# A change to a kernel

A Trainium2 kernel in raw Bass. Each change is traced through the code before it is run; then its result is given, and at the end why.

## The inputs

From the reference program:

~~~python
D_MODEL = 1024
BATCH = 1
SEQ = 512
DEPTH = 2
GRID_W = 64
CTX_LEN = 256
FOUR_GROUPS = 4
FOUR_GC = D_MODEL // 8
FOUR_WIDTH = FOUR_GROUPS * FOUR_GC
NA_HEADS = 8
NA_HEAD_DIM = D_MODEL // 16
NA_WIDTH = NA_HEADS * NA_HEAD_DIM
NA_WIN_ROWS = 8
NA_WIN_COLS = 16
POOL_SIZES = (2, 4, 8, 16)
POOL_GC = D_MODEL // len(POOL_SIZES)
MLP_HIDDEN = 4 * D_MODEL
N_MOD = 6
RMS_EPS = 1e-6
N_EVEN = (DEPTH + 1) // 2
N_ODD = DEPTH // 2
DEPTH_2 = 1
ATTN_HEAD_DIM = 64
ATTN_Q_HEADS = 16
ATTN_KV_HEADS = 2
ATTN_GROUP = ATTN_Q_HEADS // ATTN_KV_HEADS
ATTN_WIDTH = ATTN_Q_HEADS * ATTN_HEAD_DIM
ATTN_KV_WIDTH = ATTN_KV_HEADS * ATTN_HEAD_DIM
WINDOW = 128
ATTN_BLOCK = 128
HGRN_EXPAND = 128
HGRN_HEADS = D_MODEL // HGRN_EXPAND
HGRN_K = HGRN_EXPAND
HGRN_V = D_MODEL // HGRN_HEADS
HGRN_KEY_WIDTH = HGRN_HEADS * HGRN_K
HGRN_WIDTH = HGRN_HEADS * HGRN_V
CHUNK = 64
FFN_HIDDEN = -(-(8 * D_MODEL) // (3 * 256)) * 256
EPS = 1e-6
NEG_INF = -1e30
IN_WIDTH = sum(IN_SPLITS)
def setup_inputs(seed=0):
    out = dict(first_inputs(seed))
    for name, value in second_inputs(seed + 1).items():
        if name != "x":
            out[name + "_2"] = value
    return out
def setup_inputs(seed=0):
    import zlib
    import numpy as np
    out = dict(_drawn_inputs(seed))
    spreads = {}
    factors = {'norm1_g': 5.946,
     'q_norm_g': 8.0,
     'k_norm_g': 8.0,
     'rpb': 8.0,
     'norm_mix_g_2': 4.952,
     'b_in_2': 8.0,
     'attn_sinks_2': 58.927,
     'hgrn_lb_logits_2': 8.0,
     'hgrn_norm_g_2': 8.0,
     'norm_ffn_g_2': 3.247}
    for name, (base, spread) in spreads.items():
        noise = np.random.default_rng([zlib.crc32(name.encode()), seed]).standard_normal(out[name].shape)
        drawn = base * np.exp(spread * noise) if base else spread * noise
        out[name] = __import__('jax').numpy.asarray(drawn.astype(out[name].dtype))
    for name, factor in factors.items():
        out[name] = (out[name] * factor).astype(out[name].dtype)
    return out
~~~

## The kernel

This version passes the check below. Parts that the changes do not touch are left out, as marked.

~~~python
from contextlib import ExitStack
import numpy as np
import concourse.bass as bass
from concourse import mybir
F32 = mybir.dt.float32
F32R = mybir.dt.float32r
ALU = mybir.AluOpType
ACT = mybir.ActivationFunctionType
AX_X = mybir.AxisListType.X
P = 128
D = 1024
KC = D // P
S = 512
# ... lines 14 to 18 left out
KB = 1024
# ... lines 20 to 25 left out
FG = 4
RAW = 4
PLAN = [("v", 2), ("k", 2), ("q", 2), ("f", 2), ("wout", 4), ("mlp0", 32), ("pool", 4), ("mlp1", 32),
# ... lines 29 to 32 left out
    _at += _n
BLOCKS = _at
NORM = {"x": 0, "ctx": 1, "mlp0": 2, "pool": 3, "mlp1": 4, "mix2": 5, "ffn": 6, "final": 7}
H_FROM = {"mlp0": FIRST["wout"], "pool": FIRST["mlp0"] + 28, "mix2": FIRST["mlp1"] + 28,
          "ffn": FIRST["wout2"], "final": FIRST["ffn"] + 30}
# ... lines 38 to 44 stand in the diff
HG_HEADS = 8
def build_program(nc, t):
    es = ExitStack()
    with es:
        def sem(name):
            return es.enter_context(nc.semaphore(name))
        base = 16512
        def at(name, shape, dt, offset):
            return nc.alloc_sbuf_tensor_at(name, shape, dt, offset=base + offset)
        o = 0
        h = at("h", [P, KC, S], F32, o); o += 16 * KB
        uh = at("uh", [P, KC, S], F32R, o); o += 16 * KB
        ul = at("ul", [P, KC, S], F32R, o); o += 16 * KB
# ... lines 58 to 63 left out
        A = o
        o += 92 * KB
        con = at("con", [P, C_END + 3], F32, o); o += 1568
        vec = at("vec", [P, V_END + 5], F32, o); o += 640
        bmod = at("bmod", [P, 96], F32, o); o += 384
        modc = at("modc", [P, 96], F32, o); o += 384
# ... lines 70 to 75 left out
        rc = at("rc", [P, 2, 4], F32, o); o += 32
# ... lines 77 to 92 left out
        w4 = at("w4", [P, FG, P], F32, A + 61 * KB)
# ... lines 94 to 97 left out
        ff = at("ff", [P, FG, 2, S // 2], F32, A + 72 * KB)
        sc = at("sc", [P, 3, 2, S], F32, A + 68 * KB)
        pT = at("pT", [P, 2, 2, S], F32, A + 80 * KB)
        sq = at("sq", [P, 2, S], F32, A + 80 * KB)
        tt = at("tt", [P, 2, S], F32, A + 84 * KB)
        ysb = at("ysb", [P, 2, 4, P], F32, A + 80 * KB)
        cw = at("cw", [P, FG, 2 * P], F32, A + 84 * KB)
        sqs0 = at("sqs0", [P, S], F32, A + 88 * KB)
# ... lines 106 to 111 stand in the diff
        ml = at("ml", [P, KC, S], F32R, A + 48 * KB)
        rsb = at("rsb", [P, S], F32, A + 78 * KB)
        ccol = at("ccol", [P, 2], F32, A + 77 * KB)
        r1 = at("r1", [P, 2, S], F32, A + 64 * KB)
        v1 = at("v1", [P, 2, S], F32, A + 68 * KB)
        band = at("band", [P, 3, FG, 144], F32, A)
        zt = at("zt", [P, FG, 4, BC], F32, A + 16 * KB)
# ... lines 119 to 154 left out
        bank = [nc.alloc_psum_tensor(f"bank{i}", [P, S], F32) for i in range(8)]
# ... lines 156 to 162 left out
        macc, mcol_full, mcol_used = sem("macc"), sem("mcol_full"), sem("mcol_used")
# ... lines 164 to 166 left out
        sq_summed, sq_ready, sq_added, sum_full, root_ready, rstd_ready, rms_full = (
            sem("sq_summed"), sem("sq_ready"), sem("sq_added"), sem("sum_full"), sem("root_ready"), sem("rstd_ready"), sem("rms_full"))
# ... lines 169 to 183 left out
        pt_full, pt_copied, o_full, o_hi, o_lo = sem("pt_full"), sem("pt_copied"), sem("o_full"), sem("o_hi"), sem("o_lo")
# ... lines 185 to 209 left out
        ident = con[:, C_ID:C_ID + P]
        ones_h = con[:, C_ONH:C_ONH + P]
        ones_v = con[:, C_ONV:C_ONV + P]
        sel = con[:, C_SEL:C_SEL + 2]
        one_col = con[:, C_ONE:C_ONE + 1]
        eps_col = con[:, C_EPS:C_EPS + 1]
# ... lines 216 to 218 left out
        def mod(layer, j, k):
            return modc[:, 48 * layer + 8 * j + k:48 * layer + 8 * j + k + 1]
# ... lines 221 to 226 left out
        def chunks_of(b, per=0):
# ... lines 228 to 252 left out
        def added(name):
            return 6 * (NORM[name] - 2 - (NORM[name] > NORM["mlp1"]))
        def norm_sqs(name):
            return sqs0 if name == "ctx" else sqs1
        def norm_banks(name):
            return bank[6], bank[7]
# ... lines 259 to 262 left out
        def mod_bank(p):
            return bank[0] if MOD_EARLY <= 2 * p < MOD_MID else bank[7]
        def mod_part(m):
            if MOD_EARLY <= m < MOD_MID:
# ... lines 267 to 270 left out
        def plain_gain(name, k):
# ... lines 272 to 274 left out
            return vec[:, c:c + 1]
        def h_wait(eng, name, k):
# ... lines 277 to 282 left out
            if name == "mlp1":
# ... lines 284 to 302 left out
        def _(sp):
# ... lines 304 to 308 left out
            def load_mod(m, q=0, per=0):
                if m < 2 and not per:
                    sp.wait_ge(mod0_full, 8)
                else:
                    mod_summed(sp, m - 2, q, per)
                if m == MOD_EARLY:
                    wait_block(sp, 7)
                sp.dma_start(mod_part(m), t["w_modr"][count(m, q, per)]).then_inc(mraw_full[m % 2], 16)
            sp.dma_start(craw[:], t["c_cols"]).then_inc(c_in, 16)
            sp.dma_start(con[:, 0:C_END], t["consts"]).then_inc(const_in, 16)
            sp.dma_start(vec[:, 0:V_END], t["vecs"]).then_inc(const_in, 16)
# ... lines 320 to 331 left out
            for b in range(8):
                if 4 <= b + 2 <= 8:
                    load(b + 2, t["w_in"][b + 2] if b < 6 else t["w_out"][0])
                if 2 * b < MOD_EARLY:
                    load_mod(2 * b)
                    load_mod(2 * b + 1)
# ... lines 338 to 345 left out
                if b == 5:
# ... lines 347 to 349 left out
                    mod_summed(sp, MOD_EARLY - 1)
# ... lines 351 to 355 left out
            for m in range(MOD_EARLY, MOD_MID):
                load_mod(m)
            sp.wait_ge(y_full, FG)
# ... lines 359 to 362 left out
            for m in range(MOD_MID, MOD0):
                load_mod(m)
            m0 = FIRST["mlp0"]
            with sp.Fori(0, 4) as q:
                for j in range(8):
# ... lines 368 to 375 stand in the diff
                if g == 0:
                    wait_block(sp, FIRST["pool"] - 1)
                    sp.dma_start(band[:], t["band"]).then_inc(band_in, 16)
            b0 = FIRST["mlp1"]
# ... lines 380 to 414 left out
        def _(act):
# ... lines 416 to 431 left out
            def squares(name, src, ks, n=S):
                i = NORM[name]
                for k in ks:
# ... lines 435 to 437 left out
                    elif i:
                        act.wait_ge(sum_full, i)
                    act.activation(sq[:, k % 2, 0:n], src[:, k, :], ACT.Square).then_inc(sq_ready, 1)
            def plain_highs(name, ks):
                for k in ks:
# ... lines 443 to 445 left out
                    act.activation(plain(name)[0][:, k, :], h[:, k, :], ACT.Identity, scale=plain_gain(name, k)).then_inc(xhi_ready, 1)
            def statistics(name, ks):
                for k in ks:
                    squares(name, h, (k,))
                    if name in EARLY:
                        plain_highs(name, (k,))
# ... lines 452 to 458 stand in the diff
                    if beside is not None and k in (2, 3):
                        split(beside, part=k - 2)
                    if between is not None and k == 6:
                        between()
# ... lines 463 to 467 left out
                    else:
                        ins = act.activation(hi[:, k, :], tt[:, k % 2, 0:n], ACT.Identity, bias=shift(k))
# ... lines 470 to 473 left out
            for k in range(KC):
                h_wait(act, "x", k)
                act.activation(sqx[:, k, :], h[:, k, :], ACT.Square).then_inc(sq_ready, 1)
# ... lines 477 to 481 left out
            def squares_ctx(ks):
                for k in ks:
                    h_wait(act, "ctx", k)
                    act.activation(sqc[:, k, :], ctxT[:, k, :], ACT.Square).then_inc(sq_ready, 1)
            rows_out(0)
            for k in range(KC):
                act.wait_ge(t_ready, k + 1)
                act.activation(uh[:, k, :], tt[:, k % 2, :], ACT.Identity, bias=mx[:, k, 0, 0:1]).then_inc(uhi_ready, 1)
# ... lines 490 to 499 left out
            def hn_square(i):
# ... lines 501 to 503 left out
                act.activation(sq[:, i % 2], hn_place(i)[0], ACT.Square).then_inc(hsq_ready, 1)
            def hn_root(i):
# ... lines 506 to 508 left out
                if HN[i][0] == "q":
                    act.activation(tt[:, i % 2], bank[6][:], ACT.Sqrt, bias=epsq_col, scale=float(DH)).then_inc(hroot_ready, 1)
                else:
                    act.activation(tt[:, i % 2], bank[6][:], ACT.Sqrt, bias=eps_col).then_inc(hroot_ready, 1)
            for b in range(8):
# ... lines 514 to 521 left out
                for half in range(2):
# ... lines 523 to 530 left out
                        act.wait_ge(bank_full[bi], used(b) + 1)
                        act.activation(vnat[:, 2 * half:2 * half + 2, BC * b:BC * b + BC],
                                       bank[bi][:].rearrange("p (a n) -> p a n", a=2), ACT.Copy).then_inc(bank_free[bi], 1)
                    if b >= 6:
                        act.wait_ge(bank_full[bi], used(b) + 1)
# ... lines 536 to 546 stand in the diff
                for e in range(2):
                    x = sc[:, i % 3, e, :]
                    act.wait_ge(smax, 2 * i + e + 1)
                    act.activation(x, x, ACT.Exp, scale=-1.0, bias=stat[:, 3 + 10 * (i % 2), e:e + 1],
                                   accum_out=stat[:, 7 + 10 * (i % 2), e:e + 1]).then_inc(p_exp, 1)
# ... lines 552 to 557 left out
            def o_high(hp):
                act.wait_ge(o_full, 4 * hp + 4)
                if hp == 0:
                    mod_summed(act, MOD_MID - 1)
                act.activation(uh[:, 4 + hp, :].rearrange("p (r w c) -> p w r c", r=ROWS, c=QC),
# ... lines 563 to 579 left out
            def mlp(layer, after):
                b0 = FIRST[f"mlp{layer}"]
                def group(q, last=False, first=False):
                    for j in range(8):
                        for half in range(2 if j < 4 else 0):
                            bi, m = bank_of(b0 + j, half), 2 * j + half
                            if first and j == 0:
# ... lines 587 to 589 left out
                                act.activation(r1[:, m % 2], tt[:, half], ACT.Relu, bias=ccol[:, half:half + 1]).then_inc(first_done, 1)
# ... lines 591 to 596 left out
                        if last and j >= 4:
                            if j < 7 or after not in EARLY:
                                statistics(after, (2 * (j - 4), 2 * (j - 4) + 1))
                            else:
                                statistics(after, (6,))
                                split(b0 + 33)
                                statistics(after, (7,))
# ... lines 604 to 608 left out
                root(after)
                if layer == 0:
                    split(b0 + 33)
            highs("mlp0", lambda k: mod(0, 3, k), uh)
# ... lines 613 to 620 left out
            highs("pool", lambda k: mod(1, 0, k), uh, between=lambda: pool_out(0))
            for g in range(1, FG):
                pool_out(g)
            for k in range(KC):
                h_wait(act, "mlp1", k)
                act.wait_ge(sum_full, NORM["mlp1"]) if k < 2 else act.wait_ge(sq_summed, k - 1)
                act.activation(sq[:, k % 2], h[:, k, :], ACT.Square).then_inc(sq_ready, 1)
            root("mlp1")
            highs("mlp1", lambda k: mod(1, 3, k), uh)
            mlp(1, "mix2")
            highs("mix2", None, uh)
# ... lines 632 to 634 left out
            for j in range(5):
                for half in range(2 if j < 4 else 1):
                    bi = bank_of(b0 + j, half)
                    out, col = (aqT[:, 2 * j + half, :], V_BQ + 2 * j + half) if j < 4 else (akT[:], V_BK)
                    if j == 0:
                        act.wait_ge(bank_free[bi], used(b0) + 1)
                        act.activation(out, tt[:, half], ACT.Identity, bias=vec[:, col:col + 1]).then_inc(first_done, 1)
                        continue
                    act.wait_ge(bank_full[bi], used(b0 + j) + 1)
                    act.activation(out, bank[bi][:], ACT.Identity, bias=vec[:, col:col + 1]).then_inc(bank_free[bi], 1)
                if j:
                    split(b0 + j + 2)
            def exp2(i):
# ... lines 648 to 651 left out
                for e in range(2):
                    act.wait_ge(smax2, 2 * i + e + 1)
                    act.activation(pn2[:, i % 2, e, 0:w + 1], sc2[:, i % 2, e, 0:w + 1], ACT.Exp, scale=-1.0, bias=stat[:, 3 + 10 * (i % 2), e:e + 1],
# ... lines 655 to 682 left out
            def gate_b(g):
                b = FIRST["gb"] + g
                for half in range(2):
                    bi, m = bank_of(b, half), 2 * g + half
                    act.wait_ge(bank_full[bi], used(b) + 1)
                    act.activation(GB_GATE[g][:, half], bank[bi][:], ACT.Sigmoid, bias=vec[:, V_BGB + m:V_BGB + m + 1]).then_inc(bank_free[bi], 1)
            def head_exps(n):
                act.wait_ge(diff_ready, 2 * n + 1)
                act.activation(ex[:, 1], ex[:, 0], ACT.Exp, scale=-1.0).then_inc(ex_done, 1)
# ... lines 692 to 698 left out
            def head_gate(n):
# ... lines 700 to 703 left out
                act.activation(hg[:, n % 2], bank[bank_of(b, half)][:], ACT.Sigmoid, bias=vec[:, V_BHG + n:V_BHG + n + 1]).then_inc(bank_free[bank_of(b, half)], 1)
            def head_q(n):
# ... lines 706 to 709 left out
                act.activation(sgm[:], bank[bank_of(b, 0)][:], ACT.Sigmoid, bias=vec[:, V_BHQ + n:V_BHQ + n + 1]).then_inc(q_sig, 1)
# ... lines 711 to 715 left out
            def head_f(n):
# ... lines 717 to 721 left out
                act.activation(lf[:], bank[bi][:], ACT.Sigmoid, bias=vec[:, V_BHF + n:V_BHF + n + 1]).then_inc(f_sig, 1)
                if n >= 2:
                    act.wait_ge(kr_done, n - 1)
                act.activation(hk[:, n % 2], bank[bi][:], ACT.Sigmoid, bias=lbs[:, 2, n:n + 1], scale=-1.0).then_inc(bank_free[bi], 1)
# ... lines 726 to 733 left out
            def head_root(n):
# ... lines 735 to 737 left out
                act.activation(ort[:], bank[4][:], ACT.Sqrt, bias=eps_col).then_inc(oroot_ready, 1)
# ... lines 739 to 774 left out
            for k in range(KC):
# ... lines 776 to 778 left out
                act.activation(uh[:, k, :], merged[:, k, :], ACT.Copy).then_inc(m_hi, 1)
# ... lines 780 to 787 left out
            highs("ffn", None, uh)
# ... lines 789 to 811 left out
        def _(pool):
# ... lines 813 to 818 left out
            def add_squares(name, ks, n=S):
                i, sqs = NORM[name], norm_sqs(name)
                for k in ks:
                    if k == 0:
                        continue
                    pool.wait_ge(sq_ready, 8 * i + k + 1)
                    if k == 1:
                        if i:
                            pool.wait_ge(sum_full, i)
                        pool.tensor_tensor(sqs[:, 0:n], sq[:, 0, 0:n], sq[:, 1, 0:n], ALU.add).then_inc(sq_added, 1)
                    else:
                        pool.wait_ge(sq_added, added(name) + k - 1)
                        pool.tensor_tensor(sqs[:, 0:n], sqs[:, 0:n], sq[:, k % 2, 0:n], ALU.add).then_inc(sq_added, 1)
            split(0)
            split(1)
            for k in range(1, KC):
                pool.wait_ge(sq_ready, KC + k + 1)
# ... lines 836 to 874 left out
            def mlp(layer, after):
                def group(q, last=False):
                    for j in range(8):
                        split(FIRST[f"mlp{layer}"] + j + 1, q, 8)
                        if last and j > 4:
                            add_squares(after, (2 * (j - 5), 2 * (j - 5) + 1))
# ... lines 881 to 883 left out
                add_squares(after, (6,))
# ... lines 885 to 909 left out
        def _(pe):
# ... lines 911 to 914 left out
            def product(b, xh, xl, q=0, per=0, nk=KC, ready=None, after=None):
                pe.wait_ge(split_lo, count(b, q, per) + 1)
                order = [(k, half) for k in range(nk) for half in range(2)] if ready else [(k, half) for half in range(2) for k in range(nk)]
                for k, half in order:
                    bi = bank_of(b, half)
                    if k == 0 and (per or b >= 2):
                        pe.wait_ge(bank_free[bi], used(b, q, per))
                    if ready and not half:
                        ready(k)
                    w = slice(P * half, P * half + P)
                    last = passes(bank[bi][:], wh[:, b % 2, k, w], wl[:, b % 2, k, w], xh[:, k, :], xl[:, k, :], k == 0, k == nk - 1)
                    if k == nk - 1:
                        last.then_inc(bank_full[bi], 1)
                        if after:
                            after(half)
            def normed(name):
                return lambda k: pe.wait_ge(ulo_ready, 8 * NORM[name] + k + 1)
            def product_by_token(b, first=0, nk=KC, ready=None):
                pe.wait_ge(split_lo, b + 1)
                for half in range(2):
# ... lines 935 to 937 left out
                    for a in range(2):
                        tok = slice(P * (2 * half + a), P * (2 * half + a) + P)
                        for k in range(nk):
                            if ready and half == 0 and a == 0:
                                ready(first + k)
                            last = passes(bank[bi][:, BC * a:BC * a + BC], uh[:, first + k, tok], ul[:, first + k, tok], wh[:, b % 2, k, :], wl[:, b % 2, k, :], k == 0, k == nk - 1)
                    last.then_inc(bank_full[bi], 1)
# ... lines 945 to 959 stand in the diff
                        pe.matmul(sums_[:, a:a + 1], norm_sqs(name)[:, P * a:P * a + P], ones_v[:, 0:1], start=(a == 0), stop=False, skip_group_check=True)
                    pe.wait_ge(sq_ready, 8 * i + 8)
                    for a in range(n // P):
                        last = pe.matmul(sums_[:, a:a + 1], sq[:, 1, P * a:P * a + P], ones_v[:, 0:1], start=False, stop=(a == n // P - 1), skip_group_check=True)
                last.then_inc(sum_full, 1)
            def norm_spread(name, n=S):
# ... lines 966 to 972 stand in the diff
                if name not in ("x", "ctx"):
                    keep_clock(2)
                norm_spread(name, n)
                if name not in ("x", "ctx"):
                    keep_clock(8)
            def first_product(name, b):
                def ready(k):
# ... lines 980 to 984 left out
                product(b, *plain(name), ready=ready)
            def mod_columns(p, q=0, per=0):
                if per or p:
                    pe.wait_ge(mcol_used, p + per // 2 * q if per else p)
                mod_summed(pe, 2 * p + 1, q, per)
                for a in range(4):
                    last = pe.matmul(mod_bank(p)[:, a:a + 1], acc[:, p % 2, P * a:P * a + P], one_col, start=True, stop=True)
                last.then_inc(mcol_full, 1)
            pe.wait_ge(const_in, 48)
            pe.wait_ge(csil_ready, 1)
            def sum_x():
                pe.wait_ge(x_added, KC - 1)
                for a in range(S // P):
                    last = pe.matmul(bank[6][:, a:a + 1], sqx[:, KC - 1, P * a:P * a + P], ones_v[:, 0:1], start=(a == 0), stop=(a == S // P - 1), skip_group_check=True)
                last.then_inc(sum_full, 1)
            def sum_ctx():
                pe.wait_ge(c_added, KC - 1)
                for a in range(L // P):
                    last = pe.matmul(bank[6][:, a:a + 1], sqc[:, KC - 1, P * a:P * a + P], ones_v[:, 0:1], start=(a == 0), stop=(a == L // P - 1), skip_group_check=True)
# ... lines 1004 to 1017 left out
            def chunk_products(b, k):
# ... lines 1019 to 1021 left out
                for half in range(2):
                    bi = bank_of(b, half)
                    for a in range(2):
                        tok = slice(P * (2 * half + a), P * (2 * half + a) + P)
                        out, wh_, wl_ = bank[bi][:, BC * a:BC * a + BC], wh[:, b, k, :], wl[:, b, k, :]
                        pe.matmul(out, uh[:, k, tok], wh_, start=(k == 0 and a == 0), stop=False, skip_group_check=True)
                        pe.matmul(out, uh[:, k, tok], wl_, start=False, stop=False, skip_group_check=True)
                        last = pe.matmul(out, ul[:, k, tok], wh_, start=False, stop=(k == KC - 1 and a == 1), skip_group_check=True)
                    if k == KC - 1:
                        last.then_inc(bank_full[bi], 1)
            def head_sum(i):
# ... lines 1033 to 1035 left out
                pe.matmul(bank[6][:], ones_h, sq[:, i % 2], start=True, stop=True).then_inc(hsum_full, 1)
# ... lines 1037 to 1067 left out
            def beside(b):
                def after(half):
                    if (b, half) in HN_AFTER:
                        head_sum(HN_AFTER[b, half])
                    if (b, half) in MOD_AT:
                        mod_columns(MOD_AT[b, half])
                return after
# ... lines 1075 to 1080 left out
            mod_columns(0)
            for b in range(2, 8):
# ... lines 1083 to 1091 left out
                product(b, uh, ul, after=beside(b))
            pe.wait_ge(w4_in, 32)
            pe.wait_ge(ctx_free, 4)
            for g in range(FG):
# ... lines 1096 to 1099 left out
            def fourier_y(g):
                if g == 0:
# ... lines 1102 to 1105 left out
                    pe.wait_ge(mcol_used, MOD_EARLY // 2)
# ... lines 1107 to 1126 left out
            fourier_y(0)
            for g in range(FG):
                if g < FG - 1:
                    fourier_y(g + 1)
# ... lines 1131 to 1137 stand in the diff
                if i == 0:
                    pe.wait_ge(four_lo, 4)
                    for n in range(len(HN)):
                        hn_wait_done(pe, n)
                elif i == 1:
                    pe.wait_ge(mcol_used, MOD_MID // 2)
# ... lines 1144 to 1154 left out
            def turn(i):
                if i == 0:
                    pe.wait_ge(y_ready, FG)
                for e in range(2):
# ... lines 1159 to 1161 left out
                    for c in range(4):
                        last = pe.transpose(bank[6 + e][:, P * c:P * c + P], sc[:, i % 3, e, P * c:P * c + P], ident)
                    last.then_inc(pt_full, 1)
            def values(i):
# ... lines 1166 to 1168 left out
                if w == 0 and hp >= 2:
                    pe.wait_ge(o_lo, hp - 1)
# ... lines 1171 to 1187 left out
                for half in range(2):
                    for k in range(KC):
                        last = pe.matmul(bank[4][:, half:half + 1], raw[:, b % RAW, k, P * half:P * half + P], mod(0, 3, k), start=(k == 0), stop=(k == KC - 1))
                last.then_inc(ccol_full, 1)
# ... lines 1192 to 1200 stand in the diff
                    for j in range(8):
                        if first and j == 0:
                            first_product("mlp0", b0)
                        elif j < 4:
                            product(b0 + j, uh, ul, q, 8, ready=normed(f"mlp{layer}") if j == (1 if first else 0) else None)
                        else:
                            product(b0 + j, ah, al, q, 8,
                                    ready=(lambda k: pe.wait_ge(a_lo, SQ0 + 32 * layer + k + 1 + 8 * q)) if j == 4 else None)
                        if layer == 0 and j in ((2, 4, 6) if first else (1, 3, 5)):
                            mod_columns(MOD0 // 2 + (j - 1) // 2, q, 6)
# ... lines 1211 to 1217 left out
            for g in range(FG):
                product_by_token(b0 + g, first=2 * g, nk=2, ready=normed("pool"))
            pe.wait_ge(band_in, 16)
            for m in range(KC):
# ... lines 1222 to 1229 left out
                for i in range(4):
                    lo, hi = max(0, P * i - 8), min(S, P * i + P + 8)
                    kind = 0 if i == 0 else 2 if i == 3 else 1
                    r = lo - (P * i - 8)
# ... lines 1234 to 1239 stand in the diff
            first_product("mix2", b0)
            for j in range(1, 4):
                product(b0 + j, uh, ul, ready=normed("mix2") if j == 1 else None)
            def half_and_half(b, first_by_token, q=0, per=0):
                pe.wait_ge(split_lo, count(b, q, per) + 1)
                for half in range(2):
# ... lines 1246 to 1248 left out
                    if half == (0 if first_by_token else 1):
                        for a in range(4):
                            tok = slice(P * a, P * a + P)
                            for k in range(KC):
                                last = passes(bank[bi][:, P * a:P * a + P], uh[:, k, tok], ul[:, k, tok], wh[:, b % 2, k, w], wl[:, b % 2, k, w], k == 0, k == KC - 1)
                    else:
                        for k in range(KC):
                            last = passes(bank[bi][:], wh[:, b % 2, k, w], wl[:, b % 2, k, w], uh[:, k, :], ul[:, k, :], k == 0, k == KC - 1)
# ... lines 1257 to 1272 left out
            def turn2(i):
# ... lines 1274 to 1276 left out
                for e in range(2):
                    for a in range(keys2(ITEMS2[i][1]) // P):
                        last = pe.transpose(bank[6][:, 2 * P * e + P * a:2 * P * e + P * a + P], pn2[:, i % 2, e, P * a:P * a + P], ident)
# ... lines 1280 to 1290 left out
            def gate_part(i):
# ... lines 1292 to 1299 left out
                for k in (2 * (i % 4), 2 * (i % 4) + 1):
                    last = passes(bank[7][:], wh[:, b % 2, k, w], wl[:, b % 2, k, w], uh[:, k, :], ul[:, k, :], k == 0, k == KC - 1)
# ... lines 1302 to 1313 left out
            for j in range(4, 8):
                product(FIRST["ga"] + j, ah, al, ready=(lambda k: pe.wait_ge(o2_lo, k + 1)) if j == 4 else None)
            def attend(n):
# ... lines 1317 to 1329 left out
                for a in range(4):
                    last = pe.transpose(bank[4][:, P * a:P * a + P], ex[:, 3, P * a:P * a + P], ident)
# ... lines 1332 to 1352 left out
            def out_sum(n):
                pe.wait_ge(osq_ready, n + 1)
                pe.matmul(bank[4][:], ones_v, osq[:], start=True, stop=True).then_inc(osum_full, 1)
            def unit(b, half):
# ... lines 1357 to 1359 left out
                if b < FIRST["gb"] and (b - FIRST["hgrn"]) % 4 == 1:
                    for a in range(2):
                        tok = slice(P * (2 * half + a), P * (2 * half + a) + P)
                        for k in range(KC):
                            last = passes(bank[bi][:, BC * a:BC * a + BC], uh[:, k, tok], ul[:, k, tok], wh[:, b % 2, k, :], wl[:, b % 2, k, :], k == 0, k == KC - 1)
                else:
                    w = slice(P * half, P * half + P)
                    for k in range(KC):
                        last = passes(bank[bi][:], wh[:, b % 2, k, w], wl[:, b % 2, k, w], uh[:, k, :], ul[:, k, :], k == 0, k == KC - 1)
# ... lines 1369 to 1383 left out
            for j in range(2, 8):
                if j < 4:
                    product(FIRST["gb"] + j, uh, ul)
                else:
                    product(FIRST["gb"] + j, ah, al, ready=(lambda k: pe.wait_ge(y_lo, k + 1)) if j == 4 else None)
            for j in range(4):
                product(FIRST["wout2"] + j, uh, ul, ready=(lambda k: pe.wait_ge(m_lo, k + 1)) if j == 0 else None)
            b0 = FIRST["ffn"]
            first_product("ffn", b0)
            for q in range(2):
                for j in range(1 - q, 12):
                    if j < 8:
                        product(b0 + 12 * q + j, uh, ul, ready=normed("ffn") if not q and j == 1 else None)
                    else:
                        product(b0 + 12 * q + j, ah, al, ready=(lambda k: pe.wait_ge(z_lo, k + 1 + 8 * q)) if j == 8 else None)
            for j in range(10):
                if j < 6:
                    product(b0 + 24 + j, uh, ul)
                else:
                    product(b0 + 24 + j, ah, al, nk=6, ready=(lambda k: pe.wait_ge(z_lo, 16 + k + 1)) if j == 6 else None)
            normalise("final")
        @block.vector
        def _(dve):
            def norm_factor(name, n=S):
                i, c = NORM[name], n // P
# ... lines 1409 to 1415 stand in the diff
                dve.tensor_tensor(mx[:, u], bank[4 + u % 2][:, 2 * P:2 * P + 4].rearrange("p (e a) -> p e a", a=2), b.to_broadcast([P, 2, 2]), ALU.add).then_inc(mod0_ready, 1)
                dve.wait_ge(mod0_ready, u + 1)
                out = gm[:, 0:2, :].rearrange("p a k -> p (a k)")[:, 2 * u:2 * u + 2]
                dve.scalar_tensor_tensor(out, mx[:, u, 1], 1.0, vec[:, V_G1 + u:V_G1 + u + 1].to_broadcast([P, 2]), ALU.add, ALU.mult).then_inc(gx_ready, 1)
                dve.wait_ge(gx_ready, u + 1)
            def norm(name, src, gain, shift, hi, lo, n=S):
                i, rms = NORM[name], norm_banks(name)[1]
                dve.wait_ge(rms_full, i + 1)
                def scaled(k):
                    if k >= 2:
                        dve.wait_ge(ulo_ready, 8 * i + k - 1)
                    dve.scalar_tensor_tensor(tt[:, k % 2, 0:n], src[:, k, :], gain(k), rms[:, 0:n], ALU.mult, ALU.mult).then_inc(t_ready, 1)
# ... lines 1428 to 1441 left out
                for k in range(KC + 1):
                    if k < KC:
                        scaled(k)
                    if k == 0 and name in EARLY:
                        dve.tensor_copy(rsb[:], rms[:]).then_inc(rsb_ready, 1)
# ... lines 1447 to 1453 left out
            def first_scale(name, b):
                for half in range(2):
                    bi = bank_of(b, half)
                    dve.wait_ge(bank_full[bi], used(b) + 1)
                    if half == 0:
                        dve.wait_ge(rsb_ready, EARLY[name] + 1)
                        dve.wait_ge(ulo_ready, 8 * NORM[name] + 8)
                    dve.tensor_tensor(tt[:, half], bank[bi][:], rsb[:], ALU.mult).then_inc(bank_free[bi], 1)
            def gain_of(n, scale, g):
                dve.scalar_tensor_tensor(gm[:, n, :], scale, 1.0, g, ALU.add, ALU.mult).then_inc(gain_ready, 1)
                dve.wait_ge(gain_ready, n - 1)
            def mod_sum(m, q=0, per=0):
                n, p = (4 * m + 4 * per * q, m // 2 + per // 2 * q) if per else (4 * m, m // 2)
                a, part, k0 = acc[:, m // 2 % 2], mod_part(m), 4 * (m % 2)
                dve.wait_ge(mraw_full[m % 2], 16 * (m // 2 + 1) + 8 * per * q if per else 16 * (m // 2 + 1))
                if m % 2 == 0:
                    if per and m == MOD0:
                        dve.wait_ge(mcol_full, p)
                    elif m >= 4:
                        dve.wait_ge(mcol_full, p - 1)
                    dve.tensor_scalar(a, part[:, 0], csil[:, 0, 0:1], None, ALU.mult).then_inc(macc, 1)
                for k in range(1 - m % 2, 4):
                    dve.wait_ge(macc, n + k)
                    dve.scalar_tensor_tensor(a, part[:, k], csil[:, k0 + k, 0:1], a, ALU.mult, ALU.add).then_inc(macc, 1)
            def mod_store(p, q=0, per=0):
                dve.wait_ge(mcol_full, p + 1 + per // 2 * q if per else p + 1)
                c = 16 + 4 * p
                if per:
                    c = c + 2 * per * q
                    out, b = modc[:, bass.ds(c, 4)], bmod[:, bass.ds(c, 4)]
                else:
                    out, b = modc[:, c:c + 4], bmod[:, c:c + 4]
                dve.tensor_tensor(out, mod_bank(p)[:, 0:4], b, ALU.add).then_inc(mcol_used, 1)
# ... lines 1487 to 1491 left out
            for k in range(1, KC):
                dve.wait_ge(sq_ready, k + 1)
# ... lines 1494 to 1498 left out
            norm("x", h, lambda k: gain_x(k, 0), lambda k: mx[:, k, 0, 0:1], uh, ul)
            norm_factor("ctx", L)
            norm("ctx", ctxT, lambda k: gain_x(k, 1), lambda k: mx[:, k, 0, 1:2], uch, ucl, L)
            def hn_scale(i):
                src, free, out = hn_place(i)
                dve.wait_ge(hroot_ready, i + 1)
                dve.reciprocal(tt[:, i % 2], tt[:, i % 2]).then_inc(hrstd_ready, 1)
                dve.wait_ge(hrstd_ready, i + 1)
                if HN[i][0] != "q":
                    dve.scalar_tensor_tensor(out, src, vec[:, V_KG:V_KG + 1], tt[:, i % 2], ALU.mult, ALU.mult).then_inc(free, 1)
                    return
                for w in range(QT):
                    last = dve.scalar_tensor_tensor(out[:, P * w:P * w + P].rearrange("p (r c) -> p r c", c=QC), by_column(src, QC * w, QC),
                                                    vec[:, V_QG:V_QG + 1], by_column(tt[:, i % 2], QC * w, QC), ALU.mult, ALU.mult)
                last.then_inc(free, 1)
            for p in range(3):
                mod_sum(2 * p)
                mod_sum(2 * p + 1)
                if p:
                    mod_store(p - 1)
            for b in range(3, 8):
                for half in (-1, 0, 1):
                    if (b, half) in HN_AFTER:
                        hn_scale(HN_AFTER[b, half])
                    if (b, half) == (3, 0):
                        mod_store(2)
            for a in range(2):
                dve.wait_ge(cw_full, a + 1)
                dve.tensor_copy(cw[:, 2 * a:2 * a + 2, :].rearrange("p a n -> p (a n)"), bank[4 + a][:]).then_inc(cw_ready, 1)
            mod_sum(MOD_EARLY)
            mod_sum(MOD_EARLY + 1)
# ... lines 1530 to 1539 stand in the diff
                if i >= 3:
                    dve.wait_ge(pt_full, 2 * (i - 2))
                else:
                    dve.wait_ge(four_full, 4)
                for e in range(2):
# ... lines 1545 to 1547 left out
            def normalise(i):
                dve.wait_ge(p_exp, 2 * i + 2)
                dve.reciprocal(stat[:, 9 + 10 * (i % 2), :], stat[:, 7 + 10 * (i % 2), :]).then_inc(p_recip, 1)
# ... lines 1551 to 1554 left out
            def o_low(hp):
                dve.wait_ge(o_hi, hp + 1)
                for w in range(QT):
                    out = by_column(ul[:, 4 + hp, :], QC * w, QC)
                    src = bank[2 + hp % 2][:, P * w:P * w + P].rearrange("p (r c) -> p r c", c=QC)
                    last = dve.tensor_tensor(out, src, by_column(f32(uh[:, 4 + hp, :]), QC * w, QC), ALU.subtract)
                last.then_inc(o_lo, 1)
# ... lines 1562 to 1569 left out
            def add_to_h(b, m, gate, q=0, per=0):
                bi = bank_of(b, m % 2)
                dve.wait_ge(bank_full[bi], used(b, q, per) + 1)
                if gate is None:
                    ins = dve.tensor_tensor(h[:, m, :], bank[bi][:], h[:, m, :], ALU.add)
                else:
                    ins = dve.scalar_tensor_tensor(h[:, m, :], bank[bi][:], gate, h[:, m, :], ALU.mult, ALU.add)
# ... lines 1577 to 1583 stand in the diff
                    dve.tensor_copy(ccol[:], bank[4][:, 0:2]).then_inc(ccol_ready, 1)
                for half in range(2):
                    add_to_h(b, 2 * (b - 8) + half, mod(0, 2, 2 * (b - 8) + half), 0)
# ... lines 1587 to 1596 stand in the diff
                b0, n0 = FIRST[f"mlp{layer}"], 32 * layer
                def group(q, last=False, first=False):
                    for j in range(8):
                        if first and j == 0:
                            first_scale("mlp0", b0)
                        if layer == 0 and j < 6:
                            mod_sum(MOD0 + j, q, 6)
# ... lines 1604 to 1620 left out
                        if layer == 0 and j in ((2, 4, 6) if first else (1, 3, 5)):
                            mod_store(MOD0 // 2 + (j - 1) // 2, q, 6)
# ... lines 1623 to 1632 left out
            norm("mlp0", h, lambda k: gm[:, 2, k:k + 1], lambda k: mod(0, 3, k), uh, ul)
# ... lines 1634 to 1636 left out
            gain_of(3, modc[:, 56:64], vec[:, V_G1 + 8:V_G1 + 16])
            gain_of(4, modc[:, 80:88], vec[:, V_G2 + 8:V_G2 + 16])
            dve.tensor_tensor(gm[:, 5, :], modc[:, 64:72], vec[:, V_PS:V_PS + 8], ALU.mult).then_inc(gain_ready, 1)
            norm_factor("pool")
            norm("pool", h, lambda k: gm[:, 3, k:k + 1], lambda k: mod(1, 0, k), uh, ul)
# ... lines 1642 to 1645 left out
            norm_factor("mlp1")
            norm("mlp1", h, lambda k: gm[:, 4, k:k + 1], lambda k: mod(1, 3, k), uh, ul)
            mlp(1)
            dve.tensor_tensor(lbs[:, 0, :], vec[:, V_LB:V_LB + 8], vec[:, V_LB + 8:V_LB + 16], ALU.subtract).then_inc(lb_ready, 1)
            dve.tensor_scalar(lbs[:, 2, :], vec[:, V_BHF:V_BHF + 8], -1.0, None, ALU.mult).then_inc(lb_ready, 0 + 1)
            norm_factor("mix2")
            norm("mix2", h, lambda k: vec[:, V_MIX + k:V_MIX + k + 1], None, uh, ul)
# ... lines 1653 to 1658 left out
            dve.tensor_tensor(av[:], bank[bank_of(b, 1)][:].rearrange("p (a n) -> p a n", a=4),
                              bvrow[:].rearrange("p (a n) -> p a n", a=1).to_broadcast([P, 4, P]), ALU.add).then_inc(bank_free[bank_of(b, 1)], 1)
            sinks = vec[:, V_SINK:V_SINK + 16].rearrange("p (e c) -> p c e", e=2)
# ... lines 1662 to 1673 left out
            def total2(i):
                dve.wait_ge(p2_exp, 2 * i + 2)
                dve.reciprocal(stat[:, 9 + 10 * (i % 2), :], stat[:, 7 + 10 * (i % 2), :]).then_inc(p2_recip, 1)
# ... lines 1677 to 1683 left out
            def gate_out(g):
                b, half = FIRST["ga"] + g // 2, g % 2
                dve.wait_ge(bank_full[bank_of(b, half)], used(b) + 1)
                dve.tensor_scalar(merged[:, g, :], bank[7][:], vec[:, V_BGA + g:V_BGA + g + 1], None, ALU.add).then_inc(bank_free[bank_of(b, half)], 1)
# ... lines 1688 to 1705 left out
            def merged_low(k):
                dve.wait_ge(m_hi, k + 1)
                dve.tensor_tensor(ul[:, k, :], merged[:, k, :], f32(uh[:, k, :]), ALU.subtract).then_inc(m_lo, 1)
# ... lines 1709 to 1724 left out
            def head_out(n):
# ... lines 1726 to 1730 left out
                dve.reciprocal(ort[:], ort[:]).then_inc(orstd_ready, 1)
# ... lines 1732 to 1745 left out
            def head_q(n):
# ... lines 1747 to 1750 left out
                dve.scalar_tensor_tensor(hq[:, n % 2], bank[bank_of(b, 0)][:], vec[:, V_BHQ + n:V_BHQ + n + 1], sgm[:], ALU.add, ALU.mult).then_inc(bank_free[bank_of(b, 0)], 1)
# ... lines 1752 to 1761 left out
            def head_scan(n):
# ... lines 1763 to 1771 left out
                dve.tensor_tensor(ex[:, 0].rearrange("p (j t) -> p j t", t=64), c, c[:, :, 31:32].to_broadcast([P, 8, 64]), ALU.subtract).then_inc(diff_ready, 1)
                dve.tensor_tensor(ex[:, 3].rearrange("p (j t) -> p j t", t=64), c[:, :, 63:64].to_broadcast([P, 8, 64]), c, ALU.subtract).then_inc(diff_ready, 1)
# ... lines 1774 to 1780 left out
            def pair_values(n, half):
# ... lines 1782 to 1787 left out
                dve.tensor_tensor(hv[:, i % 2, 2 * half:2 * half + 2, :], bank[bi][:].rearrange("p (a n) -> p a n", a=2), row.to_broadcast([P, 2, BC]), ALU.add)\
                   .then_inc(bank_free[bi], 1)
            def head_copy(n):
                dve.wait_ge(osq_ready, n + 1)
                dve.tensor_scalar(onum[:], bank[5][:], vec[:, V_HG + n:V_HG + n + 1], None, ALU.mult).then_inc(on_ready, 1)
# ... lines 1793 to 1834 left out
            norm("ffn", h, lambda k: vec[:, V_FFN + k:V_FFN + k + 1], None, uh, ul)
# ... lines 1836 to 1870 left out
            dve.wait_ge(rms_full, NORM["final"] + 1)
            for k in range(KC):
                dve.scalar_tensor_tensor(fin[:, k, :], h[:, k, :], vec[:, V_FIN + k:V_FIN + k + 1], norm_banks("final")[1][:], ALU.mult, ALU.mult).then_inc(out_ready, 1)
# ... lines 1874 to 1879 left out
def layout(i):
# ... lines 1881 to 1885 left out
    t["w_modf"] = blocks(i["w_mod"][0][:, :2048].reshape(D, 2, KC, P).transpose(0, 2, 1, 3).reshape(D, 2048))
# ... lines 1887 to 1892 left out
    for l in range(2):
        t[f"w1_{l}"] = blocks(i["w_mlp1"][l])
        t[f"w2_{l}"] = np.concatenate([blocks(i["w_mlp2"][l][D * q:D * q + D]) for q in range(4)])
# ... lines 1896 to 1908 left out
    q_, f_, v_, g_ = (w[:, x].reshape(D, 4, 2, P) for x in (hq, hf, hi, hg))
    t["w_hg"] = blocks(np.stack([q_[:, :, 0], f_[:, :, 0], v_[:, :, 0], v_[:, :, 1], q_[:, :, 1], f_[:, :, 1], g_[:, :, 0], g_[:, :, 1]], axis=2).reshape(D, 4 * D))
    t["w_out2"] = blocks(i["w_out_2"][0])
    gate, up = (i[n][0].reshape(D, 11, 1, BC) for n in ("w_ffn_gate_2", "w_ffn_up_2"))
    t["w_gu"] = blocks(np.concatenate([gate, up], axis=2).reshape(D, 22 * BC))
    down = np.zeros((3 * D, D), f)
    down[:2816] = i["w_ffn_down_2"][0]
    t["w_dn"] = np.concatenate([blocks(down[D * g:D * g + D]) for g in range(3)])
# ... lines 1917 to 1953 left out
    band = np.zeros((P, 3, FG, 144), f)
# ... lines 1955 to 1965 left out
def kernel(**inputs):
# ... lines 1967 to 1975 left out
    return got.transpose(1, 0, 2).reshape(D, S).T.reshape(1, S, D)
~~~

## The check

Each version is built for the chip and then run in the instruction-level simulator with its race detector on. The run must end, and the outputs must be finite and agree with the reference within bounds. A version can fail by a data race, a semaphore race, a deadlock, NaN or inf, wrong values, a read of memory that it has not written, or a refusal by the build. The simulator fills memory that was never written with NaN and refuses most reads of bytes that still belong to an earlier tile.

## Change 1, to the kernel above

~~~diff
--- before.py
+++ after.py
@@ -38,7 +38,7 @@
 EARLY = {"mlp0": 0, "mix2": 1, "ffn": 2}
 THIRD = {"mlp0": FIRST["mlp0"] + 2, "mix2": FIRST["aq"] + 2, "ffn": FIRST["ffn"] + 2}
 MOD0 = 16
-MOD_EARLY, MOD_MID = 6, 12
+MOD_EARLY, MOD_MID = 6, 10
 C_ID, C_ONH, C_ONE, C_EPS, C_EPSQ, C_ONV, C_SEL, C_END = 0, 128, 256, 257, 258, 259, 387, 389
 V_G1, V_G2, V_QG, V_KG, V_MIX, V_FFN, V_FIN, V_PS, V_HG, V_BQ, V_BK, V_BGA, V_BGB, V_BHQ, V_BHF, V_BHG, V_LB, V_SINK, V_END = (
     0, 16, 32, 33, 34, 42, 50, 58, 66, 74, 82, 83, 91, 99, 107, 115, 123, 139, 155)
@@ -106,6 +106,7 @@
         sqs1 = at("sqs1", [P, S], F32, A + 72 * KB)
         mask = at("mask", [P, 3, 256], F32, A + 24 * KB)
         acc = at("acc", [P, 2, 2 * BC], F32, A + 88 * KB)
+        rrow = at("rrow", [P, 2, P], F32, A + 88 * KB)
         ah = at("ah", [P, KC, S], F32R, A)
         al = at("al", [P, KC, S], F32R, A + 16 * KB)
         mh = at("mh", [P, KC, S], F32R, A + 32 * KB)
@@ -368,8 +369,8 @@
                     if j == 4:
                         sp.wait_ge(ccol_full, 1)
                     load(m0 + j, (t["w1_0"] if j < 4 else t["w2_0"])[4 * q + j % 4], q, 8)
-                    if j < 6:
-                        load_mod(MOD0 + j, q, 6)
+                    if j >= 2:
+                        load_mod(MOD0 + j - 2, q, 6)
             b0 = FIRST["pool"]
             for g in range(FG):
                 load(b0 + g, t["w_pool"][g], nk=2)
@@ -452,7 +453,8 @@
             def root(name, n=S):
                 i = NORM[name]
                 act.wait_ge(sum_full, i + 1)
-                act.activation(rc[:, 0, 0:n // P], norm_banks(name)[0][:, 0:n // P], ACT.Sqrt, bias=eps_col, scale=P / D).then_inc(root_ready, 1)
+                out, c = (rrow[:, 0, :], P) if name == "mlp1" else (rc[:, 0, 0:n // P], n // P)
+                act.activation(out, norm_banks(name)[0][:, 0:c], ACT.Sqrt, bias=eps_col, scale=P / D).then_inc(root_ready, 1)
             def highs(name, shift, hi, n=S, beside=None, between=None):
                 i = NORM[name]
                 for k in range(KC):
@@ -536,11 +538,15 @@
                         if b == 6 and half == 0:
                             act.wait_ge(vwin_in, 16 * 32)
                         act.activation(fT[:, 2 * (b - 6) + half, :], bank[bi][:], ACT.Copy).then_inc(bank_free[bi], 1)
-            for g in range(FG):
+            def y_copy(g):
                 act.wait_ge(y_full, g + 1)
                 if g >= 2:
                     act.wait_ge(four_full, g - 1)
                 act.activation(ysb[:, g % 2], bank[6 + g % 2][:].rearrange("p (a n) -> p a n", a=4), ACT.Copy).then_inc(y_ready, 1)
+            y_copy(0)
+            for g in range(FG):
+                if g < FG - 1:
+                    y_copy(g + 1)
                 act.wait_ge(four_full, g + 1)
                 act.activation(uh[:, g, :], bank[4 + g % 2][:], ACT.Copy).then_inc(four_hi, 1)
             def exp(i):
@@ -945,15 +951,18 @@
             def keep_clock(n):
                 for _ in range(n):
                     pe.matmul(bank[5][:, 0:P], ident, ident, start=True, stop=True)
+            def row_sum(k):
+                pe.wait_ge(sq_ready, 8 * NORM["mlp1"] + k + 1)
+                for a in range(S // P):
+                    last = pe.matmul(norm_banks("mlp1")[0][32 * a:32 * a + 32, 0:P], ones_v[:, 0:32], sq[:, k % 2, P * a:P * a + P], start=(k == 0), stop=(k == KC - 1), skip_group_check=True)
+                if k < KC - 1:
+                    last.then_inc(sq_summed, 1)
+                return last
             def norm_sum(name, n=S):
                 i, sums_ = NORM[name], norm_banks(name)[0]
                 if name == "mlp1":
-                    for k in range(KC):
-                        pe.wait_ge(sq_ready, 8 * i + k + 1)
-                        for a in range(n // P):
-                            last = pe.matmul(sums_[:, a:a + 1], sq[:, k % 2, P * a:P * a + P], ones_v[:, 0:1], start=(k == 0 and a == 0), stop=(k == KC - 1 and a == n // P - 1), skip_group_check=True)
-                        if k < KC - 1:
-                            last.then_inc(sq_summed, 1)
+                    row_sum(KC - 2)
+                    last = row_sum(KC - 1)
                 else:
                     pe.wait_ge(sq_added, added(name) + 6)
                     for a in range(n // P):
@@ -966,7 +975,10 @@
                 i, rms = NORM[name], norm_banks(name)[1]
                 pe.wait_ge(rstd_ready, i + 1)
                 for a in range(n // P):
-                    last = pe.matmul(rms[:, P * a:P * a + P], rc[:, 1, a:a + 1].to_broadcast([P, P]), ident, start=True, stop=True)
+                    if name == "mlp1":
+                        last = pe.matmul(rms[:, P * a:P * a + P], one_col[32 * a:32 * a + 1].to_broadcast([1, P]), rrow[32 * a:32 * a + 1, 1, :], start=True, stop=True)
+                    else:
+                        last = pe.matmul(rms[:, P * a:P * a + P], rc[:, 1, a:a + 1].to_broadcast([P, P]), ident, start=True, stop=True)
                 last.then_inc(rms_full, 1)
             def normalise(name, n=S):
                 norm_sum(name, n)
@@ -1131,7 +1143,7 @@
                 fourier_out(g)
                 if g == 0:
                     pe.wait_ge(bank_free[bank_of(6, 0)], used(6) + 1)
-                else:
+                elif g < 3:
                     mod_columns(MOD_EARLY // 2 + g - 1)
             def scores(i):
                 hp, w = PAIRS[i]
@@ -1192,9 +1204,10 @@
             for b in range(8, 12):
                 if b == 11:
                     shift_columns(FIRST["mlp0"])
-                product(b, uh, ul, ready=(lambda k: pe.wait_ge(o_lo, max(k - 3, 1))) if b == 8 else None)
+                product(b, uh, ul, ready=(lambda k: pe.wait_ge(o_lo, max(k - 3, 1))) if b == 8 else None,
+                        after=(lambda half: mod_columns(5) if half == 0 else None) if b == 9 else None)
                 if b % 2:
-                    mod_columns(MOD_MID // 2 + (b - 8) // 2)
+                    mod_columns(6 + (b - 8) // 2)
             def mlp(layer):
                 b0, i = FIRST[f"mlp{layer}"], NORM[f"mlp{layer}"]
                 def group(q, first=False):
@@ -1234,6 +1247,8 @@
                     last = pe.matmul(bank[4 + m % 2][:, lo:hi], zt[:, g, i, w], band[:, kind, g, r:r + hi - lo],
                                      start=(i == 0), stop=(i == 3), skip_group_check=True)
                 last.then_inc(yp_full, 1)
+                if m >= 2:
+                    row_sum(m - 2)
             normalise("mlp1")
             mlp(1)
             b0 = FIRST["aq"]
@@ -1409,7 +1424,10 @@
                 dve.wait_ge(root_ready, i + 1)
                 if i:
                     dve.wait_ge(rms_full, i)
-                dve.reciprocal(rc[:, 1, 0:c], rc[:, 0, 0:c]).then_inc(rstd_ready, 1)
+                if name == "mlp1":
+                    dve.reciprocal(rrow[:, 1, :], rrow[:, 0, :]).then_inc(rstd_ready, 1)
+                else:
+                    dve.reciprocal(rc[:, 1, 0:c], rc[:, 0, 0:c]).then_inc(rstd_ready, 1)
             def columns_ready(u):
                 dve.wait_ge(mod0_full, u + 1)
                 b = bmod[:, u:u + 9:8].rearrange("p (e a) -> p e a", a=1)
@@ -1530,10 +1548,10 @@
             for g in range(FG):
                 dve.wait_ge(four_hi, g + 1)
                 dve.tensor_tensor(ul[:, g, :], bank[4 + g % 2][:], f32(uh[:, g, :]), ALU.subtract).then_inc(four_lo, 1)
+                if g == 0:
+                    mod_sum(MOD_EARLY + 2)
+                    mod_sum(MOD_EARLY + 3)
                 if g < 2:
-                    mod_sum(MOD_EARLY + 2 * g + 2)
-                    mod_sum(MOD_EARLY + 2 * g + 3)
-                if g < 3:
                     mod_store(MOD_EARLY // 2 + g)
             def row_max(i):
                 dve.wait_ge(s_full, i + 1)
@@ -1577,7 +1595,6 @@
                 ins.then_inc(bank_free[bi], 1)
             mod_sum(MOD_MID)
             mod_sum(MOD_MID + 1)
-            gain_of(2, modc[:, 32:40], vec[:, V_G2:V_G2 + 8])
             for b in range(8, 12):
                 if b == 11:
                     dve.wait_ge(ccol_full, 1)
@@ -1587,10 +1604,15 @@
                     if b > 8:
                         plain_lows("mlp0", (2 * (b - 9) + half,))
                 if b == 8:
-                    mod_sum(MOD_MID + 2)
-                    mod_sum(MOD_MID + 3)
+                    mod_sum(12)
+                    mod_store(5)
+                    dve.wait_ge(mcol_used, 6)
+                    gain_of(2, modc[:, 32:40], vec[:, V_G2:V_G2 + 8])
+                    mod_sum(13)
                 if b % 2:
-                    mod_store(MOD_MID // 2 + (b - 8) // 2)
+                    mod_store(6 + (b - 8) // 2)
+                if b in (9, 10):
+                    mod_sum(b + 5)
             plain_lows("mlp0", (6, 7))
             dve.wait_ge(mcol_used, MOD0 // 2)
             def mlp(layer):
~~~

### Trace

1. Hunks in order.
- `MOD_MID` 12 to 10: touches `mod_bank`, `mod_part`, the `load_mod` ranges, the waits in `o_high` and `scores`.
- New `rrow` [128, 2, 128] fp32 at A+88 KB: 1024 bytes per partition over `acc` slot 0 (2048 bytes) and `sqs0`.
- SP: the `load_mod(MOD0 + ...)` calls move from j=0..5 to j=2..7.
- ACT `root`: for mlp1 reads bank[6][:, 0:128], writes `rrow[:, 0]`.
- ACT: `y_copy(g+1)` is issued before the `four_hi` copy of g.
- PE `row_sum`: outputs to bank[6] partitions 32a..32a+31; `sq_ready`, `sq_summed`.
- PE `norm_spread` mlp1: four K=1 matmuls from partitions 32a into bank[7].
- PE: Fourier loop drops `mod_columns(5)`; it moves to b=9, half 0.
- PE: `row_sum(m-2)` inside the pool loop.
- DVE: reciprocal on `rrow`; `mod_sum`, `mod_store`, `gain_of(2)` reordered.

2. Counts of the mod pipeline. Order of p on PE: Fourier g=1,2 gives 3,4; b=9 half 0 gives 5; after b=9 gives 6; after b=11 gives 7. DVE stores: 3,4 (g<2), 5 (b=8), 6 (b=9), 7 (b=11). `dve.wait_ge(mcol_used, MOD0 // 2)` needs 8 stores, p=0..7. DVE sums run 6,7,8,9,10,11,12,13,14,15 in order, so `macc` values 4m+k stay right.

3. Can b=8 on DVE deadlock? `mod_sum(12)` waits `mcol_full >= 5` (p=4, done in the Fourier loop). `mod_store(5)` waits `mcol_full >= 6`, from PE after b=9 half 0. That product waits `bank_free` for an earlier use of its bank, not for anything after `mod_store(5)`; `add_to_h` for b=8 is issued before. `mod_columns(5)` needs `mcol_used >= 5` and sum 11, both earlier on DVE. `mod_columns(6)` needs sum 13, issued at b=8. `mod_columns(7)` needs sum 15, issued at b=10. `mod_sum(14)` waits `mcol_full >= 6`, met. No cycle here.

4. `gain_of(2)` reads `modc[:, 32:40]`: p=4 writes 32..35, p=5 writes 36..39 (c = 16+4p). The new `dve.wait_ge(mcol_used, 6)` covers both writes.

5. `mod_bank(5)`: 2p=10 is no longer below `MOD_MID`, so bank[7]. PE writes bank[7][:, 0:4] at b=9, after the attention transposes into bank[7]. Product b=8 waits `o_lo` up to 4 at k=7, which follows `o_hi` and `o_full`; the lines linking `pt_copied` to `values` are left out. `scores` i=1 waits `mcol_used >= 5`, which covers the last bank[0] store, p=4. `o_high` now waits for sum 9 only; `mod_part` for m=10,11 is left out.

6. SP in the mlp0 loop: `load_mod(16 + j - 2)` still waits `mod_summed(m-2)`. DVE waits `mraw_full` for m=16+j at step j; SP issues it after `load(m0+j+2)`. At j=2, `mod_sum(18)` needs the load after block m0+4, which follows `ccol_full` and a free raw slot. The body of `load` is left out. Six loads per trip remain, so counts match.

7. ACT Fourier order: y_copy(0), y_copy(1), hi(0), y_copy(2), hi(1), y_copy(3), hi(2), hi(3). PE order: y0, y1, out0, y2, out1, y3, out2, out3. y_copy(2) waits `y_full >= 3` and `four_full >= 1`; y_copy(3) waits `y_full >= 4`, `four_full >= 2`, which protects `ysb[:, 1]`. Bank[4] reuse at out2 needs `four_lo` 1, hence hi(0), issued before y_copy(2). No printed line closes a cycle.

8. `row_sum` order. ACT square k waits `h_wait("mlp1", k)`, then `sum_full >= 4` for k<2 or `sq_summed >= k-1`. PE: m=2 gives row_sum(0), m=7 gives row_sum(5), then `norm_sum` gives 6 and 7. `sq_summed` reaches 7; square 7 needs 6, set by row_sum(5). Square k depends on pool output m=k, which PE issued before row_sum(k). `sq[:, k % 2]` is rewritten only after row_sum(k-2). Bank[6] was last read by `root("pool")`; PE waited `rstd_ready` for pool since, which follows `root_ready`.

9. `row_sum` accumulation. lhsT [128, 32], rhs [128, 128], output 32 partitions starting at 0, 32, 64, 96: column tiles, all on row tile 0. At k=0 each has `start=True`; the Trainium skill, "PSUM — Partial Sum Buffer", states the cleared region is bank × written quadrants, so the four groups are independent. All 128 partitions × 128 columns are written before `root` reads them. The scale: `ones_v[:, 0:32]` uses the same constant block as `ones_v[:, 0:1]`; its fill is left out, but `out_sum` uses it as a full averaging matrix.

10. `rrow` against `acc`. The last `acc` slot 0 write is in mlp0 on DVE; the last PE read is the final `mod_columns`. `root("mlp1")` waits `sum_full >= 5`, a later PE matmul. The Trainium skill, "TensorE: Matmul & The Clock Gate", has matmuls ending in program order, so the read is finished. ACT writes `rrow[:, 0]`, DVE reads after `root_ready >= 5`, writes `rrow[:, 1]`, PE reads after `rstd_ready >= 5`. Each read has a writer under that name.

11. `norm_spread` for mlp1, by hand:
- a=0: lhsT `one_col[0:1]`, rhs `rrow[0:1, 1, :]`, out bank[7][:, 0:128].
- a=1: operands start at partition 32, out bank[7][:, 128:256].
- a=2: partition 64, columns 256..383.
- a=3: partition 96, columns 384..511.
Values are right: partition 32a holds the factors of tokens 128a..128a+127. The operand start partition picks the row tile, so these are row tiles 0, 32, 64, 96. All four write all 128 partitions of bank[7], one 2 KiB bank.

12. Does anything separate the four? `pe.wait_ge(rstd_ready, i + 1)` stands before the loop; only the last matmul carries `then_inc(rms_full, 1)`; no wait or drain lies between them. Matmuls on different row tiles run concurrently, starting a few ns apart; program order of start and end does not keep them from overlapping. The PSUM page states that different row tiles may not access one bank at the same time, that software must synchronise them, and that disjoint columns do not help: two such writes of one tiling mode in one bank × quadrant raise the collision error at 4 or more columns. Here each writes 128 columns in all four quadrants. The old form used K=128 from partition 0, a single row tile. This is a PSUM bank conflict among the four new matmuls.

13. Neighbours: `keep_clock` writes bank[5], outside this conflict. With `row_sum` pulled into the pool loop, `keep_clock(2)` follows row_sum(7), which waited for square 7 and so for h chunk 7 from bank[5].

14. Weighing. Steps 2 to 4 and 7 to 10 close on printed waits. Steps 5 and 6 leave parts to omitted lines and show no fault. A build refusal of the column tile at 96 or of the broadcast lhsT is possible but not shown by any printed line. The conflict of step 12 is present on every schedule, at the mlp1 norm. The forecast is a failure by PSUM bank conflict among the row-tiled matmuls into bank[7].

Verdict before the run: it fails with a data race (chance of passing: 22 in 100).

### Result

The version failed with a data race.

~~~text
PsumBankConflict: PSUM bank conflict (core 0): PE WRITE(bank7) and the earlier PE WRITE(bank7) both use PSUM bank 7, partitions 0-31, and nothing orders them: the earlier instruction is PE instruction #3189 and engine PE is only synchronized with PE instructions through #3186. PSUM collision: two Tensor Engine matmuls from different row tiles (stationary operands at SBUF partitions 0 and 32, tiling mode 32x128) write the same PSUM bank quadrant (partitions 0-127 and 0-127) without ordering. The PE array runs different row tiles of one tiling mode concurrently; on trn2 this is NRT error 1004 (PSUM_COLLISION) at 4 or more fp32 columns per matmul and silently wrong sums at 1-2 columns.
Prior Instruction I-6418 :  PE Matmult wait:S[rstd_ready]>=5 out=[dt.float32@bank7_set:[[512, 128], [1, 128]]] in=[dt.float32@rrow_101_set+128:[[256, 1], [1, 128]], dt.float32@con_58_set+256:[[392, 1], [0, 128]]] start_tensor_calc=True stop_tensor_calc=True tile_size=(32, 128) tile_position=(0, 0) 
Current Instruction I-6419 :  PE Matmult out=[dt.float32@bank7_set+128:[[512, 128], [1, 128]]] in=[dt.float32@rrow_101_set+8320:[[256, 1], [1, 128]], dt.float32@con_58_set+12800:[[392, 1], [0, 128]]] start_tensor_calc=True stop_tensor_calc=True tile_size=(32, 128) tile_position=(32, 0) 
~~~

## Trying a fix

Step 12 found this fault: I-6418 and I-6419 are its a=0 and a=1 matmuls, at row tiles (0, 0) and (32, 0), both writing bank 7. A repair must put all four on one row tile; identity columns select partition 32a without an added wait.

~~~diff
--- before.py
+++ after.py
@@ -977,5 +977,5 @@
                 for a in range(n // P):
                     if name == "mlp1":
-                        last = pe.matmul(rms[:, P * a:P * a + P], one_col[32 * a:32 * a + 1].to_broadcast([1, P]), rrow[32 * a:32 * a + 1, 1, :], start=True, stop=True)
+                        last = pe.matmul(rms[:, P * a:P * a + P], ident[:, 32 * a:32 * a + 1].to_broadcast([P, P]), rrow[:, 1, :], start=True, stop=True)
                     else:
                         last = pe.matmul(rms[:, P * a:P * a + P], rc[:, 1, a:a + 1].to_broadcast([P, P]), ident, start=True, stop=True)
~~~

Every spread matmul now contracts 128 partitions from partition 0, so one row tile remains. Column 32a of `ident` is one only at partition 32a, so the product is that row of `rrow`. All 128 rows are written and finite, and `rstd_ready` covers them. No count or space changes. The remaining risk is a later fault that the conflict hid, such as another tensor over `rrow`; a pass is expected. Chance of passing: 88 in 100.

The patched version passed the check.

The pass confirms that one row tile removes the conflict and that selection through `ident` keeps the values within the check's bounds; the patched version was not run on a chip. It cures the fault and adds no wait, giving up only the four separate row tiles and any overlap among them. "A repair must put all four on one row tile" is too strong: different banks, or an ordering between the writes, would also do.

## Why change 1 failed

The message and the Trainium skill, "PSUM — Partial Sum Buffer", agree on the rule: different row tiles of one tiling mode may not write one bank quadrant at once, and software must order them. The old branch was protected because its operands, `rc[:, 1, a:a + 1].to_broadcast([P, P])` and `ident`, span all partitions from 0. A chip would meet this fault too: the same page reports an error for such writes at this width (not run here).

The trace in hindsight. Step 12 decided it, on the row tiles and columns counted in step 11. One sentence is too strong: step 14's "Steps 2 to 4 and 7 to 10 close on printed waits", since steps 3, 7, 8 and 9 also lean on left-out lines. Steps 5 and 6 rested on left-out lines (`pt_copied` to `values`, `mod_part`, `load`), step 3's "That product waits `bank_free` for an earlier use of its bank" on the left-out bodies of `bank_of` and `used`, step 7 on left-out Fourier waits, step 9 on the unprinted fill of `ones_v`, and step 8's "Square k depends on pool output m=k" and step 13's "h chunk 7 from bank[5]" on the left-out `h_wait` body. The patched version keeps all those lines and passed, so those doubts are settled for the check. The failing version was built and simulated, so step 14's doubt about a build refusal of the column tile at 96 or the broadcast operand is closed.

To carry over. When a change slices matmul operands at SBUF partitions 32a, work out each matmul's row tile and check whether any two from different row tiles of one tiling mode write the same PSUM bank and quadrant with nothing that orders one after the other; disjoint columns do not separate them.
